# A change to a kernel

A Trainium2 kernel in Tile. Each change is traced through the code before it is run; then its result is given, and at the end why.

## The inputs

From the reference program:

~~~python
D_MODEL = 1024
BATCH = 1
SEQ = 1024
DEPTH = 2
DEC_BATCH = 1
DEC_SEQ = 64
PAST_LEN = 512
CHUNK = 64
N_AB = (DEPTH + 1) // 2
N_CD = DEPTH // 2
EPS = 1e-6
NEG_INF = -1e30
H_A = 4
DK_A = 128
DV_A = 128
ROPE_BASE = 10000.0
H_B = 4
DH_B = 64
DV_B = 2 * DH_B
T5_BUCKETS = 32
T5_MAX_DIST = 128
Q_BLOCK = 128
H_C = 8
DH_C = 64
BAND_CHUNKS = 8
C_WINDOW = BAND_CHUNKS * CHUNK
REL_CLIP = 128
H_D = 8
P_D = 64
D_INNER = H_D * P_D
G_D = 2
N_D = 128
CONV_D = 4
CONV_DIM_D = D_INNER + 2 * G_D * N_D
D_FF = 2816
CONV_F = 3
AB_SPLITS = (H_A * DK_A, H_A * DK_A, H_A * DV_A, H_A * DV_A, H_B * 2 * DH_B, H_B * 2 * DH_B, H_B * DV_B)
D_IN_AB = sum(AB_SPLITS)
D_OUT_AB = H_A * DV_A + H_B * DV_B
CD_SPLITS = (H_C * DH_C, H_C * DH_C, H_C * DH_C, D_INNER, CONV_DIM_D, H_D)
D_IN_CD = sum(CD_SPLITS)
D_OUT_CD = H_C * DH_C + D_INNER
kernel_name = 'streaming_hybrid_retention_diffattn_band_ssd'
~~~

The reference program's inputs, by name, type and shape:

~~~text
x_prompt: float32 [1, 1024, 1024]
x_sample: float32 [1, 64, 1024]
cache_ret_state: float32 [1, 1, 4, 128, 128]
cache_b_k: float32 [1, 1, 512, 4, 128]
cache_b_v: float32 [1, 1, 512, 4, 128]
cache_c_k: float32 [1, 1, 512, 8, 64]
cache_c_v: float32 [1, 1, 512, 8, 64]
state_d_conv: float32 [1, 1, 3, 1024]
state_d_ssm: float32 [1, 1, 8, 64, 128]
state_ffn_conv: float32 [2, 1, 2, 2816]
c_prompt: float32 [1, 1024]
c_sample: float32 [1, 1024]
w_mod: float32 [2, 1024, 6144]
b_mod: float32 [2, 6144]
norm_g: float32 [2, 2, 1024]
final_g: float32 [1024]
t5_table: float32 [32, 4]
w_in_ab: float32 [1, 1024, 3584]
w_out_ab: float32 [1, 1024, 1024]
ret_gn: float32 [1, 512]
lam_q: float32 [1, 2, 64]
lam_k: float32 [1, 2, 64]
diff_gn: float32 [1, 128]
w_in_cd: float32 [1, 1024, 3080]
w_out_cd: float32 [1, 1024, 1024]
rel_table: float32 [1, 257, 8]
d_conv_w: float32 [1, 4, 1024]
d_conv_b: float32 [1, 1024]
d_dt_bias: float32 [1, 8]
d_a_log: float32 [1, 8]
d_skip: float32 [1, 8]
d_norm_g: float32 [1, 512]
w_up: float32 [2, 1024, 5632]
ffn_conv_w: float32 [2, 3, 2816]
ffn_conv_b: float32 [2, 2816]
w_down: float32 [2, 2816, 1024]
~~~

## The kernel

This version passes the check below. Parts that the changes do not touch are left out, as marked.

~~~python
import math
from contextlib import ExitStack
import numpy as np
import concourse.bass as bass
import concourse.tile as tile
from concourse import mybir
F32 = mybir.dt.float32
F32R = mybir.dt.float32r
AF = mybir.ActivationFunctionType
ALU = mybir.AluOpType
AX = mybir.AxisListType
PSUM = bass.MemoryType.PSUM
DRAM = bass.MemoryType.DRAM
P = 128
D = 1024
KT = 8
SEQ = 1024
DEC = 64
DFF = 2816
NF = DFF // P
NPAIR = NF // 2
# ... lines 22 to 34 left out
WU = 2112
NWA = 10
TOK = 1088
HALF = 544
SM = 480
DN = [384, 384, 320]
PIECES = [[(0, 0, 384, 2, 0)], [(0, 384, 544, 2, 0), (1, 0, 224, 162, 0)], [(1, 224, 480, 2, 0), (1, 480, 544, 260, 1)]]
NST = 6
NFM = [12, 9]
# ... lines 44 to 51 stand in the diff
NLO = 2
NG = 4
LA = [4, 1]
# ... lines 55 to 64 left out
VL = 6
CLD = 1
NW = 8
# ... lines 68 to 71 left out
BW = [1.478, 2.848, 2.025, 3.0]
# ... lines 73 to 77 left out
def const_arrays():
    c = np.zeros((P, C_END), np.float64)
    i = np.arange(P)
    c[:, C_ID:C_ID + P] = np.eye(P)
    c[:, C_J:C_J + P] = np.eye(P)[::-1]
# ... lines 83 to 90 left out
    half = 64
# ... lines 92 to 108 left out
class PsPools:
    def __init__(self, tc, stack, spec, shared):
        self.t = {tag: (stack.enter_context(tc.tile_pool(name=f"ps_{tag}", bufs=b, space=PSUM, reuse_waits="tile")), shape) for tag, b, shape in spec}
# ... lines 112 to 115 left out
    def tile(self, tag, name):
        if tag == "g":
            turn = self.turns[self.n % len(self.turns)]
            self.n += 1
            if turn:
                return self.shared.tile([P, 512], F32, tag="gs", name=name)
        if tag not in self.t:
            return self.shared.tile([P, 512], F32, tag="gs", name=name)
        p, shape = self.t[tag]
        return p.tile(shape, F32, tag=tag, name=name)
def build(ctx, tc, A, O, stop=None):
    nc = tc.nc
    V, S, G, T = nc.vector, nc.scalar, nc.gpsimd, nc.tensor
    SY = nc.sync
    def pool(name, bufs=1, space=None, stack=ctx):
        kw = {} if space is None else {"space": space}
        return stack.enter_context(tc.tile_pool(name=name, bufs=bufs, reuse_waits="tile", **kw))
    cp = pool("cp")
    wrp = pool("wrp", 2)
# ... lines 135 to 138 left out
    def stt(out, in0, scalar, in1, op0, op1, **kw):
        V.scalar_tensor_tensor(out=out, in0=in0, scalar=scalar, in1=in1, op0=op0, op1=op1, **kw)
    def dram1(name, rows, cols):
        return dp.tile([rows, cols], F32, name=name, tag=name)
# ... lines 143 to 150 left out
    gmod = [cp.tile([P, KT, 2], F32, name=f"gmod{i}") for i in range(4)]
    nlam = cp.tile([P, 1], F32, name="nlam")
    fo = [cp.tile([P, 2, 2, NF], F32, name=f"fo{l}") for l in range(2)]
    SY.dma_start(out=ident, in_=A["cst"][:, C_ID:C_ID + P])
# ... lines 155 to 157 left out
    def w_src(w, c0, n):
        return w[:, c0:c0 + n].rearrange("(k p) n -> p k n", p=P)
    def load_raw(src, k, n, parts=1):
        raw = wrp.tile([P, WU], F32, tag="raw", name="raw")
        v = raw[:, :k * n].rearrange("p (k n) -> p k n", n=n)
        SY.dma_start(out=v, in_=src)
        return raw
    def split_w(raw, sz, urgent=False):
        hi = wsp.tile([P, WU], F32R, tag="whi", name="whi")
        lo = wsp.tile([P, WU], F32R, tag="wlo", name="wlo")
        n = 2 if urgent else 1
        for i in range(n):
            eng = V if urgent and i == 0 else G
            sl = slice(sz * i // n, sz * (i + 1) // n)
            S.copy(hi[:, sl], raw[:, sl])
            eng.tensor_tensor(out=lo[:, sl], in0=raw[:, sl], in1=hi[:, sl].bitcast(F32), op=ALU.subtract)
        return hi, lo
    def load_cols(w, c0, n=256, urgent=False):
        hi, lo = split_w(load_raw(w_src(w, c0, n), KT, n), KT * n, urgent)
        return [t[:, :KT * n].rearrange("p (k n) -> p k n", n=n) for t in (hi, lo)]
    def load_rows(w, r0):
        src = w[r0:r0 + 256, :].rearrange("(k p) n -> p k n", p=P)
        hi, lo = split_w(load_raw(src, 2, D), 2 * D)
        return [t[:, :2 * D].rearrange("p (k n) -> p k n", n=D) for t in (hi, lo)]
    def gemm_fm(ps, w, mo, a, n, ks=KT, first=True, last=True, b=2):
# ... lines 183 to 190 left out
    def fm_parts(ps, w, mo, a, n, b=2):
        whi, wlo = w
        ahi, alo = a
        mms = []
# ... lines 195 to 197 left out
        for i, (lt, rh) in enumerate(mms):
# ... lines 199 to 218 left out
    def act_tile(i, c, name=None):
        return hp.tile([P, KT, CA[c]], F32R, tag=f"h{i}{c}", name=name or f"h{i}{c}")
# ... lines 221 to 223 left out
            pair = [act_tile(i, c) for i in ("hi", "lo")]
# ... lines 225 to 252 left out
    def rstd_bcast(accs, c, dg, pp, tag="t", starts=None):
        ps = pp.tile("t", "nps")
# ... lines 255 to 259 left out
        V.tensor_scalar(out=r3, in0=ps[:, 0:3], scalar1=1.0 / D, scalar2=EPS, op0=ALU.mult, op1=ALU.add)
        G.tensor_tensor(out=r3, in0=r3, in1=mhalf[:, 0:3], op=ALU.pow)
        dv = dg[:, 0:3 * P].rearrange("p (j n) -> p j n", n=P)
        V.tensor_tensor(out=dv, in0=ident.unsqueeze(1).to_broadcast([P, 3, P]), in1=r3.unsqueeze(2).to_broadcast([P, 3, P]), op=ALU.mult)
        yield
        psb = pp.tile(tag, "nbc")
        T.matmul(out=psb[:, :3 * P], lhsT=ones, rhs=dg[:, :3 * P], start=True, stop=True)
# ... lines 267 to 273 left out
        hi, lo = a[c]
# ... lines 275 to 285 left out
        for _ in norm_steps(*args):
# ... lines 287 to 295 left out
    def load_params(st, pp, which):
# ... lines 297 to 311 left out
        for i in which:
            parts = spec[i]
# ... lines 314 to 323 left out
    fcw = [pT[1 + l][:, 0:66].rearrange("p (t f) -> p t f", f=NF) for l in range(2)]
    fcb = [pT[1 + l][:, 66:88] for l in range(2)]
# ... lines 326 to 357 left out
        V.tensor_reduce(out=m4, in_=ps.rearrange("p (j n) -> p j n", n=P), axis=AX.X, op=ALU.add)
        mod_bias(l, u, m4)
    def mod_steps(l, units, pp, stage):
        fin = None
        for u in units:
            src = mod_src(l, u)
            acc = None
            for j0 in range(0, KT, 2):
                rv = stage()[:, :512].rearrange("p (j n) -> p j n", n=256)
                SY.dma_start(out=rv, in_=src[:, j0:j0 + 2, :])
                yield
                if fin:
                    fin()
                    fin = None
                if acc is None:
                    acc = sm.tile([P, 2, 256], F32, tag="macc", name="macc", bufs=1)
                for s in range(2):
                    for j in range(j0, j0 + 2):
                        if j == 0:
                            V.tensor_scalar_mul(acc[:, s, :], rv[:, 0, :], cact[:, 0, s:s + 1])
                        else:
                            stt(acc[:, s, :], rv[:, j - j0, :], cact[:, j, s:s + 1], acc[:, s, :], ALU.mult, ALU.add)
            def fin(u=u, acc=acc):
                mod_sum(l, u, pp.tile("t", "mps"), [acc[:, s, :] for s in range(2)])
        yield
        fin()
    def mod_scale(l, i):
        sc = modT[l][:, 24 * i + 8:24 * i + 16, :]
        gb = normg[:, 2 * l + i, :].unsqueeze(2).to_broadcast([P, KT, 2])
        stt(gmod[2 * l + i], sc, 1.0, gb, ALU.add, ALU.mult)
    def sh_of(l, i):
        return modT[l][:, 24 * i:24 * i + 8, :]
    def gate_of(l, i):
        return modT[l][:, 24 * i + 16:24 * i + 24, :]
    xs_d = dram1("xspill", P, KT * XW).rearrange("p (k n) -> p k n", k=KT)
    def x_spill(x, c):
        SY.dma_start(out=xs_d[:, :, XO[c]:XO[c] + CN[c]], in_=x[c][:, :, :CN[c]])
# ... lines 395 to 400 left out
    def out_proj(w, a, gate, pp, resid, after, wts):
        def unit(u, c):
            for m in range(2):
                ps = pp.tile("g", "ops")
                gemm_fm(ps, wts[u], P * m, a[c], CN[c])
                resid(c, 2 * u + m, ps, gate)
        for u in range(2):
            unit(u, 2)
        for u in (2, 3):
            wts.append(load_cols(w, 256 * u))
        for c in range(3):
            unit(2, c)
            unit(3, c)
            after(c)
    yd = [[dram1(f"yd{l}{i}", NF * P, TOK).rearrange("(f p) n -> p f n", p=P) for i in range(2)] for l in range(2)]
    class Halves:
        def __init__(self, pool_):
            self.pool = pool_
            self.x = [[self.row(F32) for t in range(2)] for k in range(KT)]
        def row(self, dt=F32R):
            return self.pool.tile([P, HALF], dt, tag="row", name="row", bufs=NROW)
        def load(self):
            for c in (2, 0, 1):
                for k in range(KT):
# ... lines 425 to 429 left out
                    SY.dma_start(out=xs_d[:, k, XO[c] + p0:XO[c] + p0 + hi - lo], in_=self.x[k][t][:, lo:hi])
        def resid(self, c, m, ps, gate):
# ... lines 432 to 438 stand in the diff
                acc = w("nacc")
                for k in ks:
                    sq = acc if k == ks[0] else w("nsq")
                    q = 0
                    for (t, lo, hi, p0, s) in PIECES[c]:
                        S.activation(out=sq[:, q:q + hi - lo], in_=self.x[k][t][:, lo:hi], func=AF.Square)
                        q += hi - lo
# ... lines 446 to 451 stand in the diff
                    next(gen)
            except StopIteration as e:
                rs = e.value
            self.spill(c)
            for k in range(KT):
                q = 0
                for (t, lo, hi, p0, s) in PIECES[c]:
                    v = self.x[k][t][:, lo:hi]
                    r0 = q if q + hi - lo <= 2 * P or n == 3 * P else 3 * P - (hi - lo)
                    stt(v, v, gm[:, k, s:s + 1], rs[:, r0:r0 + hi - lo], ALU.mult, ALU.mult)
                    S.activation(out=v, in_=v, func=AF.Identity, bias=sh[:, k, s:s + 1])
                    q += hi - lo
        def tags(self, c):
            ts = [act_tile(i, c, "bt").rearrange("p k n -> p (k n)") for i in ("hi", "lo")]
            return [t[:, HALF * i:HALF * (i + 1)] for i in range(5) for t in ts]
        def first_terms(self):
            self.ops = {1: [], 2: []}
# ... lines 469 to 486 stand in the diff
                V.tensor_tensor(out=t4, in0=x21, in1=t2, op=ALU.subtract)
# ... lines 488 to 497 stand in the diff
    def up_raw(l, f):
        raw = wrp.tile([P, WU], F32, tag="raw", name="raw")
# ... lines 500 to 573 stand in the diff
            for i in (1, 2):
                for b, e in ((0, SM), (SM + i, HALF)):
                    stt(e2f[:, b:e], s1f[:, 2 + b - i:2 + e - i], cw[2 - i], e2f[:, b:e], ALU.mult, ALU.add)
# ... lines 577 to 583 stand in the diff
                V.tensor_mul(ef, ef, uf)
                split(u[:, :HALF], e[:, :HALF], ef, G if t else V)
# ... lines 586 to 606 stand in the diff
                for m in range(KT):
                    ps = pp.tile("g", "dps")
                    mms = []
                    for (yhi, ylo), (whi, wlo) in parts:
                        for k in range(2):
                            wh, wl = whi[:, k, P * m:P * m + P], wlo[:, k, P * m:P * m + P]
                            mms += [(wh, yhi[:, k, cs]), (wh, ylo[:, k, cs]), (wl, yhi[:, k, cs])]
                    for i, (lt, rh) in enumerate(mms):
                        T.matmul(out=ps[:, :n], lhsT=lt, rhs=rh, start=(i == 0), stop=(i == len(mms) - 1))
                    for (b, e, s) in SEG[c]:
                        o = b - (4 if s else 2)
                        stt(x[c][:, m, b:e], ps[:, o:o + e - b], gate[:, m, s:s + 1], x[c][:, m, b:e], ALU.mult, ALU.add)
                    side.step()
                if js[-1] == NPAIR - 1:
                    after(c)
    def ffn_state(l, pp):
        ps = pp.tile("t", "fops")
        T.transpose(ps[:4 * NF, :P], fo[l].rearrange("p s t f -> p (s t f)"), ident)
        ft = sm.tile([P, P], F32, tag="ft", name="ft", bufs=1)
        S.copy(ft[:4 * NF, :], ps[:4 * NF, :P])
# ... lines 627 to 630 left out
    tn5 = dram1("tn5", P, 4 * 256)
    tnr = dram1("tnr", P, 8 * 256)
    def build_bias(pp, wk, kt):
        jr = kt()[:, :P]
        SY.dma_start(out=jr, in_=A["cst"][:, C_J:C_J + P])
        SY.dma_start(out=far5, in_=A["t5_table"][15].partition_broadcast(P))
        SY.dma_start(out=farr, in_=A["rel_table"][0, 256].partition_broadcast(P))
# ... lines 638 to 641 left out
        SY.dma_start(out=tab5, in_=A["t5_table"])
        G.memset(tab[:, 20:28], 0.0)
        SY.dma_start(out=tabr[:, 0:2, :], in_=A["rel_table"][0, 0:256, :].rearrange("(k p) h -> p k h", p=P))
        SY.dma_start(out=tabr[0:1, 2, :], in_=A["rel_table"][0, 256:257, :])
# ... lines 646 to 673 left out
    pgl = ctx.enter_context(tc.tile_pool(name="pgl", bufs=2, space=PSUM, reuse_waits="tile"))
# ... lines 675 to 678 left out
    pm = PsPools(tc, sta, [("s", 2, [P, 1024]), ("t", 2, [P, 512])], pgl)
# ... lines 680 to 685 left out
    def kt_(name="kt"):
        return mp.tile([P, 512], F32, tag="kt", name=name, bufs=NKT)
    def t9(tile_):
        return tile_[:, :9 * P].rearrange("p (t n) -> p t n", n=P)
    def load_two_raw(w, c0, c1):
        raw = wrp.tile([P, WU], F32, tag="raw", name="raw")
        v = raw[:, :2048].rearrange("p (k s n) -> p k s n", s=2, n=P)
        SY.dma_start(out=v[:, :, 0, :], in_=w_src(w, c0, P))
        SY.dma_start(out=v[:, :, 1, :], in_=w_src(w, c1, P))
# ... lines 695 to 697 left out
    def split_two(raw, urgent=False):
        hi, lo = split_w(raw, 2048, urgent)
# ... lines 700 to 707 left out
        for _ in main:
# ... lines 709 to 725 left out
    SY.dma_start(out=craw[:, 0, :], in_=A["c_prompt"].rearrange("o (p j) -> (o p) j", j=KT))
    SY.dma_start(out=craw[:, 1, :], in_=A["c_sample"].rearrange("o (p j) -> (o p) j", j=KT))
    cth = sm.tile([P, 2, KT], F32, tag="cth", name="cth", bufs=1)
    S.activation(out=cth, in_=craw, func=AF.Tanh, scale=0.5)
# ... lines 730 to 739 left out
    def early(i, c):
        t = hp.tile([P, KT, CA[c]], F32, tag=f"h{i}{c}", name=f"st{i}{c}").rearrange("p k n -> p (k n)")
        return [t[:, 1024 * j:1024 * (j + 1)] for j in range(3)]
    def mod_halves(u, halves):
        src = mod_src(0, u)
        out = []
        for i, h in enumerate(halves):
            hv = h.rearrange("p (j n) -> p j n", n=256)
# ... lines 748 to 771 left out
        ps = pm.tile("g", "mps")
        for j in range(KT):
            T.matmul(out=ps[:2, :256], lhsT=cact[:, j, :], rhs=hv[j // 4][:, j % 4, :], start=(j == 0), stop=(j == KT - 1))
        row = kt_("mrow")[:, :256]
# ... lines 776 to 802 left out
        V.tensor_scalar(out=r3, in0=r3, scalar1=1.0 / D, scalar2=EPS, op0=ALU.mult, op1=ALU.add)
        G.tensor_tensor(out=r3, in0=r3, in1=mhalf[:, 0:3], op=ALU.pow)
        dg = kt_("dg")
        V.tensor_tensor(out=dg[:, :384].rearrange("p (j n) -> p j n", n=P), in0=ident.unsqueeze(1).to_broadcast([P, 3, P]), in1=r3.unsqueeze(2).to_broadcast([P, 3, P]), op=ALU.mult)
        ps = pm.tile("t", "nbc")
        T.matmul(out=ps[:, :384], lhsT=ones, rhs=dg[:, :384], start=True, stop=True)
        S.copy(rstd[:, 384 * c:384 * c + 384], ps[:, :384])
    s0, s1, s2 = early("hi", 0), early("lo", 0), early("hi", 1)
    xs = [early("lo", 2), early("lo", 1), early("hi", 2)]
    hv = {}
    x_in(0, xs[0])
    hv[0] = mod_halves(0, s0[0:2])
    hv[1] = mod_halves(1, [s0[2], s1[0]])
    x_in(1, xs[1])
    hv[2] = mod_halves(2, s1[1:3])
    hv[3] = mod_halves(3, s2[0:2])
    wqk_raw = load_two_raw(wab, 0, 512)
    hv[4] = mod_halves(4, [s2[2], fm("m4")[:, :1024]])
    hv[5] = mod_halves(5, [fm("m5")[:, :1024], fm("m5")[:, :1024]])
# ... lines 822 to 830 left out
        raw6 = wrp.tile([P, WU], F32, tag="raw", name="m6")
        hv[6] = mod_halves(6, [raw6[:, 0:1024], raw6[:, 1024:2048]])
    wqk0 = split_two(wqk_raw, True)
    load6()
    raw7 = wrp.tile([P, WU], F32, tag="raw", name="m7")
    hv[7] = mod_halves(7, [raw7[:, 0:1024], raw7[:, 1024:2048]])
# ... lines 837 to 851 left out
        hi, lo = a[c]
# ... lines 853 to 868 left out
        SY.dma_start(out=xs_d[:, k, :], in_=xk[k][:, :XW])
# ... lines 870 to 872 left out
    SY.dma_start(out=lq, in_=A["lam_q"][0].partition_broadcast(P))
    SY.dma_start(out=lk, in_=A["lam_k"][0].partition_broadcast(P))
    V.tensor_mul(lq, lq, lk)
    le = sm.tile([P, 2], F32, tag="le", name="le", bufs=1)
    V.tensor_reduce(out=le, in_=lq, axis=AX.X, op=ALU.add)
    S.activation(out=le, in_=le, func=AF.Exp)
# ... lines 879 to 883 left out
        for g, (t0, t1) in enumerate(G9):
# ... lines 885 to 892 left out
        for t0, t1 in ((0, 2), (2, 4), (4, 6), (6, 8), (8, 9)):
# ... lines 894 to 904 left out
    SY.dma_start(out=cCOS[:, :NPAD], in_=A["cst"][:, C_COS:C_SIN])
    SY.dma_start(out=cSIN[:, :NPAD], in_=A["cst"][:, C_SIN:C_END])
    SY.dma_start(out=cab[:, 0:C_COS - C_DP], in_=A["cst"][:, C_DP:C_COS])
# ... lines 908 to 913 left out
        t1 = rp.tile([P, 386], F32, tag="rt", name="rt1", bufs=NRT)
        t2 = rp.tile([P, 386], F32, tag="rt", name="rt2", bufs=NRT)
# ... lines 916 to 919 left out
    def weave(main, fill, n=1.0, side=iter(()), ns=1.0):
        acc = accs = 0.0
        def sides():
            nonlocal accs
            accs += ns
            while accs >= 1.0:
                accs -= 1.0
                next(side, None)
        for wt in main:
            acc += n * (wt or 1.0)
            while acc >= 1.0:
                acc -= 1.0
                next(fill, None)
                sides()
        for _ in fill:
            sides()
    def proj_ret(h, out, pre=None):
# ... lines 937 to 951 left out
        for t0, t1 in ((0, 2), (2, 4), (4, 6), (6, 8), (8, 9)):
# ... lines 953 to 975 left out
        for tag, t0, t1 in groups:
# ... lines 977 to 986 left out
        SY.dma_start(out=states[:, 8, :], in_=A["cache_ret_state"][0, 0, h])
        for tag, t0, t1 in groups:
# ... lines 989 to 997 left out
        SY.dma_start(out=O["ret_p"][0, 0, h], in_=states[:, 7, :])
        SY.dma_start(out=O["ret_s"][0, 0, h], in_=rso)
        yield
        o = kd
        for tag, t0, t1 in groups:
            ps = pm.tile(tag, "ops")
# ... lines 1004 to 1017 left out
        G.tensor_scalar(out=rs, in0=mv[:, :, 1], scalar1=1.0, scalar2=EPS, op0=ALU.mult, op1=ALU.add)
        G.tensor_tensor(out=rs, in0=rs, in1=mhalf[:, :9], op=ALU.pow)
# ... lines 1020 to 1285 left out
    def load_mixed(am, parts):
        for c, k0, k1, on_dve in parts:
            d0, d1, p0, p1 = fm_cols(c)
            n = d1 - d0
            raw = wrp.tile([P, WU], F32, tag="raw", name="mxl")
# ... lines 1291 to 1296 left out
    vv_, qk_, rr_ = {}, {}, {}
# ... lines 1298 to 1320 left out
    for h in range(4):
        fill = proj_ret(h + 1, rr_) if h < 3 else chain(proj_v(0), proj_diff(0))
        if h == BH:
            fill = spread(fill, build_bias(pm, wk, kt_), BR)
        weave(core_ret(h, rr_.pop(h)), fill, RW[h], mside, MS[0])
    stb.close()
    qp = pool("qpab", stack=sta)
    q_buffers(QBS[0])
    late = ()
    for h in range(4):
        if h < 3:
            fill = proj_diff(h + 1)
            if h == 0:
                pv2 = proj_v(2)
                fill = chain(fill, take(pv2, VL))
            elif h == 1:
                fill = chain(pv2, fill)
        else:
# ... lines 1339 to 1342 left out
            late = (am, ready)
            fill = early_out(am, gate_of(0, 0), wts, fm, pm, ready)
        weave(diff_attention(h, qk_.pop(h), vv_.pop(h), *late), iter(()) if late else fill, DW[h], mside, MS[1])
        if late:
            for _ in fill:
                pass
    for _ in mside:
        pass
    mod_scale(0, 1)
    sta.close()
    def block_tail(l, wout, am, nxt, side, wts):
        def work(pool_, width, n):
            def w(name, dt=F32R):
                return pool_.tile([P, width], dt, tag="w", name=name, bufs=n)
            return w
# ... lines 1358 to 1381 stand in the diff
        fp = pool(f"fp{l}", stack=st)
        pp = PsPools(tc, st, [("g", 4, [P, 512]), ("t", 2, [P, 512])], pgl)
        w = work(fp, CW, ND)
# ... lines 1385 to 1397 stand in the diff
        if c == 0:
            acts1["w"] = load_two(wcd, 2560, 2816, True)
            acts1["h"] = []
        acts1["h"] += new_act(cs=(c,))
        if c < 2:
            norm_chunk(c, x, acts1["h"], gmod[2], sh_of(1, 0), pp, w)
        else:
            acts1["acc"] = []
            for i, _ in enumerate(norm_steps(c, x, acts1["h"], gmod[2], sh_of(1, 0), pp, w)):
                if i < 2:
                    acts1["acc"].append(pgl.tile([P, 512], F32, tag="gs", name="acc0"))
                    gemm_fm(acts1["acc"][-1], acts1["w"], P * len(acts1["acc"]) - P, acts1["h"][0], CN[0], b=0)
        x_spill(x, c)
    class Modulation:
        gen, n, every = None, 0, 1
        def start(self, units, pp, stage, every):
            self.gen = mod_steps(1, units, pp, stage)
            self.n, self.every = 0, every
        def step(self):
            self.n += 1
            if self.gen is not None and self.n % self.every == 0:
                next(self.gen, None)
        def end(self):
            for _ in self.gen or ():
                pass
# ... lines 1423 to 1427 left out
    mp = pool("mpcd", stack=sta)
    stb = ctx.enter_context(ExitStack())
    rp = pool("rpcd", stack=stb)
# ... lines 1431 to 1437 left out
    def kt_(name="kt"):
        return wa(name)[:, 0:512]
# ... lines 1440 to 1453 left out
    wl = mp.tile([P, 9, 8], F32, name="wl")
    dco = mp.tile([P, 2, 3, KT], F32, name="dco")
    def project_z(g):
        n = 264 if g == 0 else 256
        raw = wrp.tile([P, WU], F32, tag="raw", name="raw")
# ... lines 1459 to 1552 left out
    def scan_group(g, xs, bt, ct):
# ... lines 1554 to 1559 left out
        def local(t):
# ... lines 1561 to 1563 left out
            t1, t2, t3, t4 = wa("t1"), rows.pop(t), wa("t3"), wa("t4")
            xdt, xw = t1[:, 0:256], t1[:, 256:512]
            wt = t2[:, 0:512].rearrange("p (h n) -> p h n", n=P)
# ... lines 1567 to 1586 left out
        def update(t, st_):
            cs, xdt, xw, wt, y, zs, btok, yt = st_
            if t == 8:
                si = rp.tile([P, 260], F32, tag="st", name="si", bufs=NST)[:, :256]
                SY.dma_start(out=si.rearrange("p (j n) -> p j n", n=P), in_=A["state_d_ssm"][0, 0, hsl].rearrange("h p n -> (h p) n").rearrange("(j r) n -> r j n", r=P))
                states[7] = rp.tile([P, 260], F32, tag="st", name="st", bufs=NST)[:, :256]
                ps = pm.tile("t", "sips")
                for j in range(2):
                    T.transpose(ps[:, P * j:P * (j + 1)], si[:, P * j:P * (j + 1)], ident)
                S.copy(states[7], ps[:, :256])
            prev = states.pop(t - 1)
            ps = pm.tile("s", "pst")
            T.matmul(out=ps[:, 0:256], lhsT=btok, rhs=xw, start=True, stop=True)
            new = rp.tile([P, 260], F32, tag="st", name="st", bufs=NST)[:, :256]
            if prev is None:
                S.copy(new, ps[:, 0:256])
            else:
                G.tensor_tensor(out=v3(new), in0=v3(prev), in1=bc(elast[:, t, hsl], 64), op=ALU.mult)
                V.tensor_add(new, new, ps[:, 0:256])
            states[t] = final[t] = new
            py = pm.tile("t", "py")
            for h in range(4):
                T.matmul(out=py[:, 64 * h:64 * (h + 1)], lhsT=wt[:, h, :], rhs=xdt[:, 64 * h:64 * (h + 1)], start=True, stop=True)
            if prev is not None:
                T.matmul(out=py[:, 256:512], lhsT=ct[:, cs], rhs=prev, start=True, stop=True)
                V.tensor_mul(v3(yt), v3(py[:, 256:512]), bc(ecum[:, t, hsl], 64))
                G.tensor_add(yt, yt, y)
                V.tensor_add(y, yt, py[:, 0:256])
            else:
                V.tensor_add(y, y, py[:, 0:256])
            G.tensor_tensor(out=y, in0=y, in1=zs, op=ALU.mult)
            ss = sm.tile([P, 1], F32, tag="ss", name="ss", bufs=3)
            S.activation(out=zs, in_=y, func=AF.Square, accum_out=ss)
            G.tensor_scalar(out=ss, in0=ss, scalar1=1.0 / 1024.0, scalar2=EPS, op0=ALU.mult, op1=ALU.add)
            G.tensor_tensor(out=ss, in0=ss, in1=mhalf[:, :1], op=ALU.pow)
            V.tensor_scalar_mul(y, y, ss)
# ... lines 1623 to 1662 left out
    def proj_ssd(g):
        bc_ = project_x(lambda: load_two(wcd, 2560 + P * g, 2816 + P * g) if g else acts1["w"], (4 + g, 6 + g), px, ("bc", g), banks6(acts1["acc"]) if g == 0 else None)
        if g == 0:
            z_ = project_z(g)
            next(bc_)
            next(z_)
            for c in range(3):
                for _ in range(2):
                    next(bc_, None)
                for _ in range(3):
                    next(z_, None)
            for _ in chain(bc_, z_):
                pass
# ... lines 1676 to 1680 left out
    def proj_band(pr):
        if pr % 2 == 0:
            vv_[pr], vv_[pr + 1] = t9(fm("v")), t9(fm("v"))
            yield from v_cols(wcd, 1024 + P * pr, (vv_[pr], vv_[pr + 1]))
            for hh in (pr, pr + 1):
                hs2 = slice(2 * hh, 2 * hh + 2)
                SY.dma_start(out=O["cv_p"][0, 0, :, hs2, :].rearrange("(t p) h n -> p t (h n)", p=P), in_=vv_[hh][:, 4:8, :])
                SY.dma_start(out=O["cv_s"][0, 0, :, hs2, :].rearrange("p h n -> p (h n)"), in_=vv_[hh][:DEC, 8, :])
        hs = slice(2 * pr, 2 * pr + 2)
# ... lines 1690 to 1693 left out
                SY.dma_start(out=O["ck_p"][0, 0, P * (t0 - 4):P * (t0 - 4 + n), hs, :].rearrange("(t p) h n -> p t (h n)", p=P), in_=kt[:, :n, :])
                if c == 2:
                    SY.dma_start(out=O["ck_s"][0, 0, :, hs, :].rearrange("p h n -> p (h n)"), in_=kt[:DEC, n, :])
# ... lines 1697 to 1702 stand in the diff
    px.clear()
    ps = pm.tile("t", "dcps")
    T.transpose(ps[:48, :P], dco.rearrange("p s t f -> p (s t f)"), ident)
    dct = sm.tile([P, P], F32, tag="ft", name="dct", bufs=1)
    S.copy(dct[:48, :], ps[:48, :P])
    for s_, nm in ((0, "dconv_p"), (1, "dconv_s")):
        SY.dma_start(out=O[nm][0, 0].rearrange("t (f p) -> (t f) p", p=P), in_=dct[24 * s_:24 * s_ + 24, :])
    def band_attention(hp_, qk, v, am=None, ready=None):
# ... lines 1711 to 1722 left out
        for m in range(2):
# ... lines 1724 to 1728 left out
            tb.append(tbm)
        def first(i, qj):
# ... lines 1731 to 1735 left out
            e = [wa("e") for _ in range(2)]
# ... lines 1737 to 1754 left out
        def second(i, e, r, nb, o):
            last = 64 if i == 8 else P
# ... lines 1757 to 1778 left out
        for i0, cnt in order:
            for i in range(i0, i0 + cnt):
# ... lines 1781 to 1791 left out
                if n_i == n8 - (CKL[1] if am else 0):
                    cv_["k"] = [wa("kc", dt=F32R)[:, 0:512] for _ in range(2)]
                    cache_kt(cv_["r"], cv_["k"])
                    yield
                def tail(i=i, i0=i0, cnt=cnt, st_=st_):
                    yield from second(i, *st_, ogs[i0][:, P * (i - i0):P * (i - i0 + 1)])
                    if i == i0 + cnt - 1:
                        if am:
# ... lines 1800 to 1802 left out
                            done.append(fin)
                        else:
                            done.append(lambda: out_tiles(hp_, ogs[i0], i0, cnt))
                pend.append(tail)
# ... lines 1807 to 1810 left out
        while done:
            done.pop(0)()
    stb.close()
    qp = pool("qpcd", stack=sta)
    q_buffers(QBS[1])
    late = ()
    for pr in range(4):
        if pr < 3:
            fill = proj_band(pr + 1)
        else:
            am = new_act(mixed=True)
            wts = [load_cols(A["w_out_cd"][0], 256 * u) for u in range(2)]
            load_mixed(am, MXC)
# ... lines 1824 to 1830 stand in the diff
    sta.close()
    fg = {}
    def finale(c, x, pp, w):
        if c == 0:
            fg["g"] = wrp.tile([P, WU], F32, tag="raw", name="fing")
            SY.dma_start(out=fg["g"][:, :D], in_=A["final_g"].partition_broadcast(P))
        for t in range(9):
# ... lines 1838 to 1841 left out
            if t % 3 == 0:
                ys = early("hi", c)
# ... lines 1844 to 1846 left out
            for hf in range(2):
                ps = pp.tile("g", "yps")
# ... lines 1849 to 1851 left out
                pss.append(ps)
# ... lines 1853 to 1855 left out
            for hf in range(2):
                sl = slice(512 * hf, 512 * hf + 512)
                stt(yo[:n, sl], pss[hf][:n, :], ss[:n, 0:1], fg["g"][:n, sl], ALU.mult, ALU.mult)
            SY.dma_start(out=(O["y_prompt"][0, P * t:P * (t + 1), :] if t < 8 else O["y_sample"][0]), in_=yo[:n, :D])
    block_tail(1, A["w_out_cd"][0], am, finale, Modulation(), wts).close()
_INS = ['x_prompt', 'x_sample', 'cache_ret_state', 'cache_b_k', 'cache_b_v', 'cache_c_k', 'cache_c_v', 'state_d_conv',
        'state_d_ssm', 'state_ffn_conv', 'c_prompt', 'c_sample', 'w_mod', 'b_mod', 'norm_g', 'final_g', 't5_table',
        'w_in_ab', 'w_out_ab', 'ret_gn', 'lam_q', 'lam_k', 'diff_gn', 'w_in_cd', 'w_out_cd', 'rel_table', 'd_conv_w',
        'd_conv_b', 'd_dt_bias', 'd_a_log', 'd_skip', 'd_norm_g', 'w_up', 'ffn_conv_w', 'ffn_conv_b', 'w_down']
# ... lines 1865 to 1887 left out
~~~

## The check

Each version is built for the chip and then run in the instruction-level simulator with its race detector on. The run must end, and the outputs must be finite and agree with the reference within bounds. A version can fail by a data race, a semaphore race, a deadlock, NaN or inf, wrong values, a read of memory that it has not written, or a refusal by the build. The simulator fills memory that was never written with NaN and refuses most reads of bytes that still belong to an earlier tile. Tile gives a tile its slot at its first write; tiles of one tag take their slots in the order in which the code first writes them, while other ready work may be reordered; a deadlock over slots is found when the kernel is built.

## Change 1, to the kernel above

~~~diff
--- before.py
+++ after.py
@@ -44,8 +44,11 @@
 NKT = 5
 NRT = 3
 MS = [0.475, 1.0]
-FS = 3
-MU = 10
+FS = 7
+MU = (4, 8)
+MC = (1.0, 1.0, 1.0)
+NPRE = 8
+YT = (0, 1, 2, 0, 1, 2, 0, 1, 0, 2)
 RW = [5.148, 7.987, 5.2, 5.2]
 BH = 1
 BR = 5
@@ -432,7 +435,7 @@
             for (t, lo, hi, p0, s) in PIECES[c]:
                 v = self.x[m][t][:, lo:hi]
                 stt(v, ps[:, p0:p0 + hi - lo], gate[:, m, s:s + 1], v, ALU.mult, ALU.add)
-        def norm(self, c, gm, sh, pp, w):
+        def norm(self, c, gm, sh, pp, w, between=None):
             n = DN[c]
             accs = []
             for eng, ks in ((G, range(NG)), (V, range(NG, KT))):
@@ -446,6 +449,8 @@
                     if sq is not acc:
                         eng.tensor_tensor(out=acc[:, :n], in0=acc[:, :n], in1=sq[:, :n], op=ALU.add)
                 accs.append(acc)
+            if between:
+                between()
             gen = rstd_bcast(accs, c, w("dg"), pp, starts=(0, P, n - P))
             try:
                 while True:
@@ -469,18 +474,16 @@
             self.spare = self.tags(0)
             for p, k0 in ((1, 0), (2, 4)):
                 for k in range(4):
-                    pair = [self.row() if p == 1 else self.spare.pop(0) for _ in range(2)]
+                    pair = [self.row() if p == 2 else self.spare.pop(0) for _ in range(2)]
                     split(*pair, self.x[k0 + k][0], V if k % 2 else G)
                     self.ops[p].append(pair)
         def last_terms(self, w):
             r1, r2 = self.tags(1), self.tags(2)
             self.ops.update({5: [], 6: [], 7: [], 3: [], 4: []})
-            self.spare += r1[6:]
-            r1[6:] = r2[8:]
-            self.spare += [self.row(), self.row()]
+            self.early, self.spare = self.spare, r1[8:] + r2[6:]
             for k in range(4):
                 (x11, x12), (x21, x22) = self.x[k], self.x[4 + k]
-                t1, t3, t2, t4 = (w(f"t{i}") for i in (1, 3, 2, 4))
+                t1, t3, t2, t4 = (w(f"t{i}")[:, :HALF] for i in (1, 3, 2, 4))
                 V.tensor_tensor(out=t3, in0=x22, in1=x12, op=ALU.subtract)
                 V.tensor_tensor(out=t2, in0=t3, in1=x11, op=ALU.add)
                 G.tensor_tensor(out=t1, in0=x12, in1=x11, op=ALU.subtract)
@@ -488,10 +491,11 @@
                 for p, src, eng in ((6, t2, V), (3, x22, G), (5, t1, G), (7, t3, V), (4, t4, V)):
                     pair = []
                     for _ in range(2):
-                        lst = {6: r2, 5: r1}.get(p, self.spare)
+                        lst = {6: self.early or r2, 5: r1}.get(p, self.spare)
                         pair.append(lst.pop(0) if lst else self.row())
                     split(*pair, src, eng)
                     self.ops[p].append(pair)
+                yield
     def split(hi, lo, src, eng):
         S.copy(hi, src)
         eng.tensor_tensor(out=lo, in0=src, in1=hi.bitcast(F32), op=ALU.subtract)
@@ -500,74 +504,120 @@
         for i, c0 in enumerate((DFF + P * f, P * f)):
             SY.dma_start(out=raw[:, 1024 * i:1024 * (i + 1)].rearrange("p (k n) -> p k n", n=P), in_=w_src(A["w_up"][l], c0, P))
         return raw
-    def up_terms(raw, first, tmp=None):
+    def up_terms(raw, tmp, first, early=True):
         hi, lo = [wsp.tile([P, WU], F32R, tag=t, name=t) for t in ("whi", "wlo")]
         a11, a12, a21, a22 = [raw[:, 512 * i:512 * (i + 1)] for i in range(4)]
         h = [hi[:, 512 * i:512 * (i + 1)] for i in range(4)]
         v = [lo[:, 512 * i:512 * (i + 1)] for i in range(4)]
         if first:
             V.tensor_tensor(out=a21, in0=a11, in1=a21, op=ALU.subtract)
-            split(h[0], v[0], a11, G)
+            if early:
+                split(h[0], v[0], a11, G)
             V.tensor_tensor(out=tmp, in0=a22, in1=a21, op=ALU.subtract)
             split(h[1], v[1], tmp, G)
-            split(h[2], v[2], a12, G)
             V.tensor_tensor(out=a11, in0=tmp, in1=a11, op=ALU.add)
-            split(h[3], v[3], a11, G)
-            V.tensor_tensor(out=a12, in0=a12, in1=tmp, op=ALU.subtract)
-            return {p: (h[i], v[i]) for i, p in enumerate((1, 6, 2, 5))}
-        for i, t in enumerate((a21, a12, a22)):
-            split(h[i], v[i], t, G)
-        return {p: (h[i], v[i]) for i, p in enumerate((7, 3, 4))}
-    def ffn_up(l, hv, pp, w, tmp, side):
+            split(h[2], v[2], a11, G)
+            return {p: (h[i], v[i]) for i, p in enumerate((1, 6, 5))}
+        split(h[0], v[0], a21, G)
+        if early:
+            split(h[1], v[1], a12, G)
+        split(h[2], v[2], a22, G)
+        V.tensor_tensor(out=a12, in0=a12, in1=tmp, op=ALU.subtract)
+        split(h[3], v[3], a12, G)
+        return {p: (h[i], v[i]) for i, p in enumerate((7, 2, 3, 4))}
+    def product(hv, wt, p, ps, first, last):
+        hi, lo = wt[p]
+        for t in range(2):
+            mms = []
+            for k in range(4):
+                wh, wl = hi[:, P * k:P * k + P], lo[:, P * k:P * k + P]
+                bh, bl = (b[:, 272 * t:272 * t + 272] for b in hv.ops[p][k])
+                mms += [(wh, bh), (wh, bl), (wl, bh)]
+            for i, (lt, rh) in enumerate(mms):
+                T.matmul(out=ps[t], lhsT=lt, rhs=rh, start=(first and i == 0), stop=(i == len(mms) - 1), skip_group_check=not first)
+    gd = [[dram1(f"gd{l}{i}", P, NPRE * 546).rearrange("p (f n) -> p f n", n=546) for i in range(2)] for l in range(2)]
+    def ffn_pre(l, hv, pp, w):
+        for f0 in range(0, NPRE, 2):
+            raw = wrp.tile([P, WU], F32, tag="raw", name="raw")
+            for i in range(2):
+                SY.dma_start(out=raw[:, 1024 * i:1024 * (i + 1)].rearrange("p (k n) -> p k n", n=P), in_=w_src(A["w_up"][l], DFF + P * (f0 + i), P))
+            hi, lo = split_w(raw, WU)
+            yield
+            ps, gs, es = [], [], []
+            for i in range(2):
+                ps.append([pp.tile("g", "pa")[:, 0:272] for _ in range(2)])
+                product(hv, {1: [t[:, 1024 * i:1024 * i + 512] for t in (hi, lo)]}, 1, ps[i], True, False)
+                gs.append(w("gs"))
+                for t in range(2):
+                    S.copy(gs[i][:, 2 + 272 * t:274 + 272 * t], ps[i][t])
+            for i in range(2):
+                f = f0 + i
+                cw = [fcw[l][:, j, f:f + 1] for j in range(3)]
+                product(hv, {2: [t[:, 1024 * i + 512:1024 * i + 1024] for t in (hi, lo)]}, 2, ps[i], False, True)
+                e = w("es")
+                G.memset(e[:, HALF:HALF + 2], 0.0)
+                for t in range(2):
+                    S.activation(out=e[:, 272 * t:272 * t + 272], in_=ps[i][t], func=AF.Identity, scale=cw[2], bias=fcb[l][:, f:f + 1])
+                S.copy(gs[i][:, 0:2], ps[i][1][:, 270:272])
+                SY.dma_start(out=gd[l][0][:, f, :], in_=gs[i][:, 0:546])
+                for j in (1, 2):
+                    for t in range(2):
+                        v = e[:, 272 * t + j:272 * t + 272 + j]
+                        stt(v, ps[i][t], cw[2 - j], v, ALU.mult, ALU.add)
+                S.activation(out=e[:, :HALF], in_=e[:, :HALF], func=AF.Gelu_apprx_tanh)
+                SY.dma_start(out=gd[l][1][:, f, :HALF], in_=e[:, :HALF])
+            yield
+    def ffn_up(l, hv, pp, w, tmp, side, last):
         raw = up_raw(l, 0)
-        wt = up_terms(raw, True, tmp())
-        def product(p, ps, first, last):
-            hi, lo = wt[p]
-            for t in range(2):
-                mms = []
-                for k in range(4):
-                    wh, wl = hi[:, P * k:P * k + P], lo[:, P * k:P * k + P]
-                    bh, bl = (b[:, 272 * t:272 * t + 272] for b in hv.ops[p][k])
-                    mms += [(wh, bh), (wh, bl), (wl, bh)]
-                for i, (lt, rh) in enumerate(mms):
-                    T.matmul(out=ps[:, t, :], lhsT=lt, rhs=rh, start=(first and i == 0), stop=(i == len(mms) - 1), skip_group_check=not first)
+        tm = tmp()
+        wt = up_terms(raw, tm, True, NPRE == 0)
         def bank2(name):
-            return pp.tile("s", name).rearrange("p (t n) -> p t n", n=512)[:, :, 0:272]
+            t = pp.tile("s", name).rearrange("p (t n) -> p t n", n=512)[:, :, 0:272]
+            return t, [t[:, i, :] for i in range(2)]
         def half(t, o=0):
             return t[:, o:o + HALF].rearrange("p (t n) -> p t n", n=272)
         for f in range(NF):
             nxt = up_raw(l, f + 1) if f + 1 < NF else None
-            wt.update(up_terms(raw, False))
+            wt.update(up_terms(raw, tm, False, f >= NPRE))
             cw = [fcw[l][:, i, f:f + 1] for i in range(3)]
             cb = fcb[l][:, f:f + 1]
             s1, u2, e1 = w("s1"), w("u2"), w("e1")
             s1f, u2f, e1f = (t.bitcast(F32) for t in (s1, u2, e1))
-            pa = bank2("pa")
-            product(1, pa, True, False)
-            S.copy(half(s1f, 2), pa)
-            pb = bank2("pb")
-            product(6, pb, True, False)
-            V.tensor_tensor(out=half(u2f), in0=half(s1f, 2), in1=pb, op=ALU.add)
-            product(2, pa, False, True)
-            G.memset(e1f[:, HALF:HALF + 2], 0.0)
-            S.activation(out=half(e1f), in_=pa, func=AF.Identity, scale=cw[2], bias=cb)
-            S.copy(s1f[:, 0:2], pa[:, 1, 270:272])
-            for i in (1, 2):
-                stt(half(e1f, i), pa, cw[2 - i], half(e1f, i), ALU.mult, ALU.add)
-            S.activation(out=e1f[:, :HALF], in_=e1f[:, :HALF], func=AF.Gelu_apprx_tanh)
-            product(5, pb, False, False)
+            if f < NPRE:
+                SY.dma_start(out=s1f, in_=gd[l][0][:, f, :])
+                SY.dma_start(out=e1f[:, :HALF], in_=gd[l][1][:, f, :HALF])
+            else:
+                pa, pas = bank2("pa")
+                product(hv, wt, 1, pas, True, False)
+                S.copy(half(s1f, 2), pa)
+            pys = [pp.tile("t", "py")[:, 0:272] for _ in range(2)]
+            product(hv, wt, 6, pys, True, True)
+            for t in range(2):
+                V.tensor_tensor(out=u2f[:, 272 * t:272 * t + 272], in0=s1f[:, 2 + 272 * t:274 + 272 * t], in1=pys[t], op=ALU.add)
+            pb, pbs = bank2("pb")
+            product(hv, wt, 5, pbs, True, False)
             u4 = w("u4")
             u4f = u4.bitcast(F32)
-            V.tensor_tensor(out=half(u4f), in0=half(s1f, 2), in1=pb, op=ALU.add)
+            V.tensor_tensor(out=half(u4f), in0=half(u2f), in1=pb, op=ALU.add)
+            pe_, pes = bank2("pe")
+            product(hv, wt, 7, pes, True, False)
+            V.tensor_tensor(out=half(u4f), in0=half(u4f), in1=pe_, op=ALU.add)
             if nxt is not None:
-                raw = nxt
-                wt.update(up_terms(raw, True, tmp()))
+                tm2 = tmp()
+                nwt = up_terms(nxt, tm2, True, f + 1 >= NPRE)
+            else:
+                last()
             side.step()
-            pe_ = bank2("pe")
-            product(7, pe_, True, False)
-            V.tensor_tensor(out=half(u4f), in0=half(u4f), in1=pe_, op=ALU.add)
-            product(3, pb, False, True)
-            V.tensor_tensor(out=half(s1f, 2), in0=half(s1f, 2), in1=pb, op=ALU.add)
+            if f >= NPRE:
+                product(hv, wt, 2, pas, False, True)
+                G.memset(e1f[:, HALF:HALF + 2], 0.0)
+                S.activation(out=half(e1f), in_=pa, func=AF.Identity, scale=cw[2], bias=cb)
+                S.copy(s1f[:, 0:2], pa[:, 1, 270:272])
+                for i in (1, 2):
+                    stt(half(e1f, i), pa, cw[2 - i], half(e1f, i), ALU.mult, ALU.add)
+                S.activation(out=e1f[:, :HALF], in_=e1f[:, :HALF], func=AF.Gelu_apprx_tanh)
+            product(hv, wt, 3, pbs, False, True)
+            V.tensor_tensor(out=half(s1f, 2), in0=half(u2f), in1=pb, op=ALU.add)
             e2 = w("e2")
             e2f = e2.bitcast(F32)
             S.activation(out=e2f[:, :HALF], in_=s1f[:, 2:2 + HALF], func=AF.Identity, scale=cw[2], bias=cb)
@@ -577,7 +627,7 @@
             V.tensor_add(e2f[:, SM:SM + 2], e2f[:, SM:SM + 2], fcor[l][:, f, :])
             G.tensor_copy(fo[l][:, :, :, f], s1f[:, HALF + 2 - 2 * DEC:HALF + 2].rearrange("p (s x) -> p s x", x=DEC)[:, :, DEC - 2:DEC])
             S.activation(out=e2f[:, :HALF], in_=e2f[:, :HALF], func=AF.Gelu_apprx_tanh)
-            product(4, pe_, False, True)
+            product(hv, wt, 4, pes, False, True)
             V.tensor_tensor(out=half(u2f), in0=half(u2f), in1=pe_, op=ALU.add)
             for t, (e, u) in enumerate(((e1, u2), (e2, u4))):
                 ef, uf = e.bitcast(F32)[:, :HALF], u.bitcast(F32)[:, :HALF]
@@ -586,21 +636,24 @@
                 for i, y in enumerate((u, e)):
                     SY.dma_start(out=yd[l][i][:, f, HALF * t:HALF * (t + 1)], in_=y.bitcast(F32)[:, :HALF])
             side.step()
-    def ffn_down(l, x, gate, pp, yp, before, after, side):
-        def load_y(j):
-            pair = []
-            for i, n in enumerate(("hi", "lo")):
-                if j < NPAIR - 1:
-                    t = act_tile(n, (j + 2) % 3, "y").rearrange("p k n -> p (k n)")[:, :2 * TOK].rearrange("p (k n) -> p k n", n=TOK)
-                else:
-                    t = yp.tile([P, 2, TOK], F32R, tag=f"y{n}", name="y")
-                SY.dma_start(out=t.bitcast(F32), in_=yd[l][i][:, 2 * j:2 * j + 2, :])
-                pair.append(t)
-            return pair
+            if nxt is not None:
+                raw, tm = nxt, tm2
+                wt.update(nwt)
+    def load_y(l, j, yp=None):
+        pair = []
+        for i, n in enumerate(("hi", "lo")):
+            if j < NPAIR - 1:
+                t = act_tile(n, YT[j], "y").rearrange("p k n -> p (k n)")[:, :2 * TOK].rearrange("p (k n) -> p k n", n=TOK)
+            else:
+                t = yp.tile([P, 2, TOK], F32R, tag=f"y{n}", name="y")
+            SY.dma_start(out=t.bitcast(F32), in_=yd[l][i][:, 2 * j:2 * j + 2, :])
+            pair.append(t)
+        return pair
+    def ffn_down(l, x, gate, pp, yp, before, after, side, part0):
         for js in [[j] for j in range(NPAIR - 2)] + [[NPAIR - 2, NPAIR - 1]]:
             if len(js) > 1:
                 before()
-            parts = [(load_y(j), load_rows(A["w_down"][l], 256 * j)) for j in js]
+            parts = [part0 if j == 0 else (load_y(l, j, yp), load_rows(A["w_down"][l], 256 * j)) for j in js]
             for c in range(3):
                 n = DN[c]
                 cs = slice(384 * c, 384 * c + n)
@@ -1358,24 +1411,32 @@
         with ExitStack() as st:
             hv = Halves(pool(f"xq{l}", stack=st))
             with ExitStack() as sn:
-                wn = work(pool(f"np{l}", stack=sn), HALF, NW)
+                wn = work(pool(f"np{l}", stack=sn), 546, NW)
                 def w(name):
                     return wn(name, F32)
                 pp = PsPools(tc, sn, [("g", 4, [P, 512]), ("t", 2, [P, 512])], pgl)
                 hv.load()
+                pre = ffn_pre(l, hv, pp, w)
                 def mid(c):
-                    hv.norm(c, gmod[2 * l + 1], sh_of(l, 1), pp, w)
+                    hv.norm(c, gmod[2 * l + 1], sh_of(l, 1), pp, w, (lambda: (next(pre), next(pre))) if c == 2 else None)
                     if c == 1:
                         hv.first_terms()
                 out_proj(wout, am, gate_of(l, 0), pp, hv.resid, mid, wts)
-                hv.last_terms(w)
+                next(pre)
+                next(pre)
+                for _ in hv.last_terms(w):
+                    next(pre, None)
+                for _ in pre:
+                    pass
             with ExitStack() as su:
                 up_ = pool(f"up{l}", stack=su)
                 pp = PsPools(tc, su, [("s", 3, [P, 1024])], pgl)
                 w = work(up_, 546, NU)
-                if l == 0:
-                    side.start(range(MU), pp, lambda: w("mh", F32), 1)
-                ffn_up(l, hv, pp, w, lambda: up_.tile([P, 512], F32, tag="s2", name="s2", bufs=1), side)
+                side.start(range(MU[0]) if l == 0 else range(20, 24), pp, lambda: w("mh", F32), 2)
+                part0 = []
+                def last():
+                    part0.append((load_y(l, 0), load_rows(A["w_down"][l], 0)))
+                ffn_up(l, hv, pp, w, lambda: up_.tile([P, 512], F32, tag="s2", name="s2", bufs=1), side, last)
                 side.end()
         st = ctx.enter_context(ExitStack())
         xp = pool(f"xp{l}", stack=st)
@@ -1385,13 +1446,12 @@
         x = x_load(xp)
         ffn_state(l, pp)
         if l == 0:
-            side.start(range(MU, 24), pp, lambda: fp.tile([P, 512], F32, tag="mh", name="mh", bufs=2), FS)
+            side.start(range(MU[0], sum(MU)), pp, lambda: fp.tile([P, 512], F32, tag="mh", name="mh", bufs=2), FS)
         def before():
             side.end()
             if l == 0:
                 mod_scale(1, 0)
-                mod_scale(1, 1)
-        ffn_down(l, x, gate_of(l, 1), pp, fp, before, lambda c: nxt(c, x, pp, lambda name, dt=F32: w(name, dt)), side)
+        ffn_down(l, x, gate_of(l, 1), pp, fp, before, lambda c: nxt(c, x, pp, lambda name, dt=F32: w(name, dt)), side, part0[0])
         return st
     acts1 = {}
     def to_layer1(c, x, pp, w):
@@ -1697,6 +1757,7 @@
         yield from project_qk(wcd, P * pr, 512 + P * pr, qk_, pr, kout)
     for _ in proj_ssd(0):
         pass
+    mside = mod_steps(1, range(sum(MU), 20), pm, lambda: kt_("mq"))
     weave(scan_group(0, px["x", 0], *px["bc", 0]), proj_ssd(1), SW[0])
     px.pop(("x", 0)), px.pop(("bc", 0))
     weave(scan_group(1, px["x", 1], *px["bc", 1]), proj_band(0), SW[1])
@@ -1824,7 +1885,10 @@
             ready = set()
             late = (am, ready)
             fill = early_out(am, gate_of(1, 0), wts, fm, pm, ready)
-        weave(band_attention(pr, qk_.pop(pr), vv_.pop(pr), *late), iter(()) if late else fill, BW[pr])
+            for _ in mside:
+                pass
+            mod_scale(1, 1)
+        weave(band_attention(pr, qk_.pop(pr), vv_.pop(pr), *late), iter(()) if late else fill, BW[pr], iter(()) if late else mside, 0 if late else MC[pr])
         if late:
             for _ in fill:
                 pass
~~~

### Trace

1. The diff in order.
 - Constants: `FS` 3→7, `MU` becomes `(4, 8)`, new `MC`, `NPRE = 8`, `YT`.
 - `norm`: a `between` callback after the accumulators.
 - `first_terms`: p=1 pairs now sit in `tags(0)` and p=2 pairs in tag "row".
 - `last_terms`: new sharing of `tags(0..2)`, temporaries cut to 544, and it becomes a generator.
 - `up_terms`: regrouped products in "whi"/"wlo".
 - `product`: hoisted, writes two PSUM slices.
 - `gd`: new DRAM tiles. `ffn_pre`: new; uses tags "raw", "whi"/"wlo", PSUM "g", "w".
 - `ffn_up`: reads `gd`, uses PSUM "gs" through "t", calls `last`.
 - `load_y`/`ffn_down`: hoisted, with a prefetched `part0`.
 - `block_tail`: width 546, drives `pre`, starts `side` for both layers.
 - `mside`: modulation units 12 to 19 in layer 1.

2. Row and tag bookkeeping. Do two operands share columns? `tags(0)` has 10 entries: p=1 pops 8 and 2 remain as `self.early`. `self.spare` is `r1[8:] + r2[6:]`, 6 entries. At k=0, `6: self.early or r2` takes the 2 early entries; k=1..3 take `r2[0:6]`. p=5 takes `r1[0:8]`. The sets are disjoint. p=3, 7 and 4 need 24: 6 spare plus 18 rows. The old code also took 18 here (2 placed in `spare`, then 16), and 8 in the first terms. At k=0 no row is taken and four x rows end their lives. Live rows then: 24 after `first_terms`, 20 after k=0, 22 after k=1 and 24 after k=2. At k=3 the p=3 pair makes 26, the x rows fall away to 22, and p=7 and p=4 return it to 26. `NROW` is left out; the old order, with two extra rows in `spare`, reaches the same 26. No new demand shows.

3. Readiness of the operands of `ffn_pre`. `between` runs in `norm(2)`. The pairs of p=1 and p=2 come from `self.x[..][0]`, and half 0 is columns 0 to 384 of chunk 0 plus 384 to 544 of chunk 1, per `PIECES`. `first_terms` follows `norm(1)`, so they are written before use. The generator yields twice for each f0 in 0, 2, 4, 6, eight times: 2 in `between`, 2 after `out_proj`, 4 with `last_terms`. The two bare `next(pre)` calls cannot exhaust it.

4. First trip of `ffn_pre`, f0=0. `raw = wrp.tile([P, WU], F32, tag="raw", name="raw")` has 2112 columns. The only writes are the DMAs to `raw[:, 1024 * i:1024 * (i + 1)]`, i = 0 and 1: columns 0 to 1023 and 1024 to 2047. The rearrange has k=8 and n=128, so each fills exactly 1024. Columns 2048 to 2111 get nothing.
 Next is `hi, lo = split_w(raw, WU)`. In `split_w`, `urgent` is False, so n=1 and `sl = slice(sz * i // n, sz * (i + 1) // n)` is 0 to 2112. Then `S.copy(hi[:, sl], raw[:, sl])` reads all 2112 columns, and the GpSimd subtraction reads `raw[:, sl]` again.
 Question: does anyone write those 64 columns (256 bytes per partition) under this tile? `raw` is a fresh tile, no memset precedes it, and the next use of `raw` is the next trip's new tile. The width is not trimmed anywhere: `sz` is passed straight through.

5. Do other callers differ? `load_rows` passes `2 * D` = 2048, `split_two` passes 2048, and `load_cols` passes `KT * n`, 2048 for n=256; all match what was loaded. 2112 would be right for n=264, as in `project_z`, where 8 × 264 columns are loaded. Here 2 × 1024 are loaded. So the read covers bytes of a "raw" slot that hold either an earlier tile's data or fill. Those columns of `hi` and `lo` feed no matmul: `product` takes slices ending at 1024·1 + 1024 = 2048. The numbers would therefore be unaffected, but the simulator refuses the read itself. This fault holds on every schedule, and it recurs at f0 = 2, 4, 6.

6. Can the build stop earlier, over slots? Tag "w" in `np`: `nacc` twice live through `between`, plus two `gs` and two `es`, makes six against `NW = 8`; `dg` comes later. PSUM: `g` 4, `t` 2 and `pgl` 2 make eight banks; `ffn_pre` holds four `pa` tiles. In `ffn_up`, three 1024-wide "s" tiles make six banks plus two shared; `pa`, `pb`, `pe` need three, and `pys` takes two "gs" tiles, read by the `u2f` additions right after. The modulation `fin` needs a "gs" slot after those reads. No cycle shows.

7. Weight slots in `ffn_up`. At trip f, `nwt` is written after products 6 and 5, the last readers of the first group; products 2, 3, 4 use the second group. `wt.update(nwt)` comes only at the end of the trip, so keys 1, 6, 5 are not replaced early. `s2` has one buffer: `tm` is last read in `up_terms(raw, tm, False, ...)` at the top of the trip, and `tm2` is written later. At f=21, `last()` writes `h*0` tiles after product 1 (f=21 ≥ 8) and product 6 have read them. The `wsp` depth is left out, but two slots suffice for this order.

8. `gd` traffic. `gs` is 2 + 2·272 = 546 columns, with 0:2 copied from `ps[i][1][:, 270:272]`; all 546 are written before its DMA. `es` gets memset 544:546 and two 272 slices, so the widest shifted slice, ending at 546, is written. In `ffn_up`, `s1f` takes 546 and `e1f[:, :HALF]` takes 544, the part later read. Both DMAs depend on the DRAM tiles, which Tile tracks. The DMAs touch SBUF and DRAM only, as the Trainium skill's PSUM page requires.

9. Modulation coverage. Layer 0's up phase does units 0 to 3, its down phase 4 to 11, `mside` 12 to 19, layer 1's up phase 20 to 23. `mod_scale(1, 0)` reads scale columns 8 to 15 (units 4 to 7), done by `before`. `mod_scale(1, 1)` reads 32 to 39 (units 16 to 19), drained first. `gate_of(1, 1)`, columns 40 to 47, comes from units 20 to 23, ended before the down phase. Order closes.

10. Weighing. Slots, banks, products and modulation show no fault in the printed lines; the depths of `wsp` and the "wa" tag are not printed. The certain fault is in steps 4 and 5: `split_w(raw, WU)` reads 64 columns that no DMA of this tile writes. It is expected to surface at the first `ffn_pre` step in layer 0, as a read of bytes that are unwritten or still an earlier tile's, before any output can be compared.

Verdict before the run: it reads memory that it has not written, or goes out of bounds (chance of passing: 4 in 100).

### Result

The version read memory that it had not written, or went out of bounds.

~~~text
RuntimeError: Attempt to read data for sbuf tensor raw_7877 (id: 847) accessed memory that's partially uninitialized
~~~

## Trying a fix

Step 4 finds the fault: `raw_7877` is the `ffn_pre` tile whose columns 2048 to 2111 stay unwritten. `split_w` needs 2048. Separately, `up_terms` labels `a22` as 3 and `a12 - tmp` as 4; the earlier code and `last_terms` pair them the other way, so both are mended.

~~~diff
--- before.py
+++ after.py
@@ -525,5 +525,5 @@
         V.tensor_tensor(out=a12, in0=a12, in1=tmp, op=ALU.subtract)
         split(h[3], v[3], a12, G)
-        return {p: (h[i], v[i]) for i, p in enumerate((7, 2, 3, 4))}
+        return {p: (h[i], v[i]) for i, p in enumerate((7, 2, 4, 3))}
     def product(hv, wt, p, ps, first, last):
         hi, lo = wt[p]
@@ -542,5 +542,5 @@
             for i in range(2):
                 SY.dma_start(out=raw[:, 1024 * i:1024 * (i + 1)].rearrange("p (k n) -> p k n", n=P), in_=w_src(A["w_up"][l], DFF + P * (f0 + i), P))
-            hi, lo = split_w(raw, WU)
+            hi, lo = split_w(raw, 2048)
             yield
             ps, gs, es = [], [], []
~~~

The split now reads exactly the two 1024-column loads, and `product` reads no further. Swapping the labels gives `x22` the weight `a12 - tmp` and `t4` the weight `a22`, without which outputs would be wrong. Neither edit takes a slot. The remaining risk is what the first stop hid: order around the prefetched tiles. Passing is more likely than not. Chance of passing: 80 in 100.

The patched version passed the check.

The run confirms that the two hunks together pass the check; the patched version was not run on a chip. Neither hunk was run alone, so the run does not prove that the swapped labels would have failed. The patch cures the read: the 64 surplus columns are no longer copied or subtracted. It adds no order, gives up no part of the change, and leaves `ffn_pre` and its overlap in place.

## Why change 1 failed

The rule is the simulator's: a copy's read of bytes never written is refused, even where no result depends on them. Before the change the printed callers of `split_w` passed the width that had been loaded, and `ffn_pre` did not exist. The surplus columns of `hi` and `lo` reach no product, so for this read alone the code shows that only the checker objects.

The second fault is of another kind, and the run stopped before any output could show it. A product's key must name the same term in the weights and in `hv.ops`. `last_terms` still builds operand 3 from `x22` and operand 4 from `t4`. The old `up_terms` paired these with `a12` minus `tmp` and with `a22`; the regrouped return exchanged the two weights. No slot or wait guards such a pairing, so the algebra gives wrong values in the sums that take products 3 and 4. That failure was not seen in a run.

The trace in hindsight. Steps 4 and 5 decided it: 2112 columns read against 2 × 1024 written, with `split_w(raw, WU)` as the cause. The counts there recompute.

Step 10 is false where it says "Slots, banks, products and modulation show no fault in the printed lines": the printed `enumerate((7, 2, 3, 4))` exchanges the weights of products 3 and 4. Step 7 checked when the slots are rewritten, not which factor each key holds. The patched version does not have the swap.

The open depths, `wsp` and "wa", did not stop the building of the failing version, which reached the simulator, and the patched version ran to the end with them.

To carry over. When a tile is filled by a new loader and handed to a shared splitter, compare the splitter's width with the columns the DMAs write. When products are regrouped, check each key's factor against the old mapping as well as its slot lifetime.
